# Transformer block: convolution and attention mixer, then product-key expert layer

A Trainium2 kernel in raw Bass, and a series of changes to it. Each change is traced through the code, then its result is given.

The kernel takes 256 tokens through a mixer of gated convolution and eight attention heads, an output projection, and an expert layer that picks experts by product keys. The sync engine streams 128-row weight blocks into the four slots of `raw`; the scalar engine makes a high part in `hi`, and GpSimd or the vector engine subtracts to make `lo`, so that the tensor engine sums high and low products in PSUM. During the eight held rows, 64 groups of four tokens build one-hot operands with `hot_ready`, `hot_weighted` and `hot_weighted_act`, and the tensor engine multiplies them into `routed`. Order between engines, and between most dependent operations of one engine, is set by explicit semaphore counts such as `block_used`, `proj_taken`, `turned_taken` and `act_step`.

## The inputs

The reference program's inputs, by name, type and shape:

~~~text
x: float32 [1, 256, 1024]
norm_mix_g: float32 [1, 1024]
w_in: float32 [1, 1024, 3072]
conv_w: float32 [1, 3, 512]
norm_conv_out_g: float32 [1, 512]
norm_attn_out_g: float32 [1, 512]
w_out: float32 [1, 1024, 1024]
norm_ffn_g: float32 [1, 1024]
peer_w_query: float32 [1, 1024, 2048]
peer_sub_keys1: float32 [1, 8, 128, 128]
peer_sub_keys2: float32 [1, 8, 128, 128]
peer_down: float32 [1, 16384, 1024]
peer_up: float32 [1, 16384, 1024]
final_norm_g: float32 [1024]
~~~

## The kernel

This version passes the check below. Parts that the changes do not touch are left out, as marked.

~~~python
import concourse.bass as bass
from concourse import mybir
from contextlib import ExitStack
P = 128
T = 256
TT = T // P
D = 1024
KC = D // P
HEADS, HD = 8, 64
NKEYS = 128
PH, TOPK = 8, 16
EPS = 1e-6
NEG = -1e30
LOWEST = -3.4e38
QK0, V0, CONV0, WOUT0, WQ0, DOWN0 = 0, 8, 12, 24, 32, 48
EARLY = 32
HELD = 8
AHEAD = EARLY + HELD
HELD0 = DOWN0 + EARLY
PAIR0 = DOWN0 + AHEAD
PAIRS = NKEYS - AHEAD
UP0 = PAIR0 + 2 * PAIRS
BLOCKS = UP0 + AHEAD
RING = 4
POOL0 = WQ0 + RING
MIXED_LO = UP0 + RING
QUAD = 4
GROUPS = T // QUAD
SPAN = GROUPS // HELD
BY_POOL = QUAD - 2
HIGH_AT = (1, 2)
LOW_AT = (4, 5, 6, 7)
LOOK = 2
(ACT_V, ACT_ROOT_MIXER, ACT_EXP, ACT_PICKED) = range(1, 5)
(X_MIXED, X_MIXED_B, PICKED_SCORES) = range(1, 4)
NORM_X, NORM_X_MIXED, NORM_FINAL = range(3)
SPLIT_X, SPLIT_MIXER, SPLIT_X_MIXED = 0, 4, 12
PE_NORMS, PE_PICKED = range(1, 3)
DVE_PICKED = 62
def split_by_pool(n):
    if CONV0 <= n < WOUT0 or POOL0 <= n < PAIR0:
        return True
    return n < MIXED_LO and n % 2 == 0
POOL_SPLITS = [sum(split_by_pool(m) for m in range(n + 1)) for n in range(BLOCKS)]
def pool_splits(n):
    return POOL_SPLITS[n]
def raw_use(n):
    if n < HELD0:
        return n // RING + 1
    if n < PAIR0:
        return HELD0 // RING + (n - HELD0) // 2 + 1
    return HELD0 // RING + (HELD // 2 if n % RING < 2 else 0) + (n - PAIR0) // RING + 1
def dve_splits(n):
    return n + 1 - POOL_SPLITS[n]
def block_kernel(nc, x, stream, keys, columns, consts, final_g, x_mixed_dram, out):
    f32, f32r, u32, bf16 = mybir.dt.float32, mybir.dt.float32r, mybir.dt.uint32, mybir.dt.bfloat16
    ALU, ACT, AX = mybir.AluOpType, mybir.ActivationFunctionType, mybir.AxisListType
    ctx = ExitStack()
    with ctx:
        def sb(name, shape, dt=f32):
            return ctx.enter_context(nc.sbuf_tensor(name, shape, dt))
        def sem(name):
            return ctx.enter_context(nc.semaphore(name))
# ... lines 64 to 80 left out
        stats = sb("stats", [P, 60])
        def view(at, *shape):
            n = 1
            for s in shape:
                n *= s
            v = big[:, at:at + n]
            if len(shape) == 2:
                v = v.rearrange("p (a b) -> p a b", b=shape[1])
            if len(shape) == 3:
                v = v.rearrange("p (a b c) -> p a b c", b=shape[1], c=shape[2])
            return v
# ... lines 92 to 129 left out
        hot_j += [hi[:, 2, b * QUAD * NKEYS:(b + 1) * QUAD * NKEYS].rearrange("p (u n) -> p u n", n=NKEYS)
                  for b in range(2)]
        root, rstd, eps = stats[:, 2:4], stats[:, 4:6], stats[:, 48:49]
        root_mixer, rstd_mixer = stats[:, 50:54], stats[:, 54:58]
        sumsq = stats[:, 6:12].rearrange("p (a t) -> p a t", t=TT)
        neg_max = stats[:, 12:16].rearrange("p (a t) -> p a t", t=2)
        prob_sum = stats[:, 16:20].rearrange("p (a t) -> p a t", t=2)
        prob_inv = stats[:, 20:24].rearrange("p (a t) -> p a t", t=2)
        gate_sum = stats[:, 24:40]
        scales = stats[:, 6:6 + 2 * SPAN * (QUAD - BY_POOL)].rearrange("p (a g u) -> p a g u", g=SPAN, u=QUAD - BY_POOL)
        g_mix, g_out, g_ffn = cols[:, 0:8], cols[:, 8:16], cols[:, 16:24]
        conv_w = cols[:, 24:36].rearrange("p (c w) -> p c w", w=3)
        acc = ctx.enter_context(nc.psum_tensor("acc", [P, 4, 512], f32))
        front = ctx.enter_context(nc.psum_tensor("front", [P, 4, 512], f32))
        work, proj = [front[:, b, :] for b in range(2)], [front[:, 2 + b, :] for b in range(2)]
        def acc_view(k):
            return acc[:, k // 2, (k % 2) * T:(k % 2 + 1) * T]
        def held_view(r, b):
            return acc[:, :, :].rearrange("p a n -> p (a n)")[:, bass.ds(r * T + b * HELD // 2 * T, T)]
        def mixer_hi(c):
            return w_hi[:, c, :] if c < 2 else act_hi[:, c, :]
        def mixer_lo(c):
            return w_lo[:, c, :] if c < 2 else act_lo[:, c, :]
# ... lines 153 to 203 left out
        w_ready = sem("w_ready")
        w_hi_ready = sem("w_hi_ready")
        w_lo_ready = sem("w_lo_ready")
        block = ctx.enter_context(nc.Block())
        def wait_low(eng, n):
            if split_by_pool(n):
                eng.wait_ge(lo_by_pool, pool_splits(n))
            else:
                eng.wait_ge(lo_by_dve, dve_splits(n))
        def piece(g, groups):
            q = groups.index(g)
            return slice(q * D // len(groups), (q + 1) * D // len(groups))
        @block.sync
        def _(sp):
            def load(n, s):
                sp.dma_start(raw[:, s, :], stream[bass.ds(n, 1), :, :].rearrange("a p n -> (a p) n")
                             ).then_inc(raw_loaded[s], 16)
            def refill(first, last, waits):
                with sp.Fori(0, (last - first) // RING) as r:
                    for s in range(RING):
                        semaphore, start, step = waits(s)
                        sp.wait_ge(semaphore, r * step + start)
                        load(r * RING + (first + s), s)
            def taking_turns(first):
                def waits(s):
                    n = first - RING + s
                    if s % 2 == 0:
                        return lo_by_pool, pool_splits(n), 2
                    return lo_by_dve, dve_splits(n), 2
                return waits
            for t in range(TT):
                sp.dma_start(x_sb[:, t, :], x[t * P:(t + 1) * P, :]).then_inc(x_loaded[t], 16)
            for s in range(RING):
                load(s, s)
            refill(RING, CONV0 + RING, taking_turns(RING))
            sp.dma_start(keys_sb, keys.rearrange("p (h n) -> p h n", n=NKEYS)).then_inc(keys_loaded, 16)
            refill(CONV0 + RING, WOUT0 + RING, lambda s: (lo_by_pool, pool_splits(CONV0 + s), RING))
            refill(WOUT0 + RING, POOL0 + RING, taking_turns(WOUT0 + RING))
            refill(POOL0 + RING, HELD0, lambda s: (lo_by_pool, pool_splits(POOL0 + s), RING))
            for s in range(2):
                wait_low(sp, HELD0 - RING + s)
                load(HELD0 + s, s)
            for n in range(HELD0 + 2, PAIR0 + 2):
                wait_low(sp, n - 2)
                load(n, n % 2)
            sp.wait_ge(router_ready, GROUPS)
            for s in (2, 3):
                load(PAIR0 + s, s)
            refill(PAIR0 + RING, MIXED_LO + RING, taking_turns(PAIR0 + RING))
            rest = BLOCKS - 2 * RING
            def by_dve(first):
                return lambda s: (lo_by_dve, dve_splits(first - RING + s), RING)
            refill(MIXED_LO + RING, rest, by_dve(MIXED_LO + RING))
            sp.wait_ge(w_lo_ready, 28)
            sp.dma_start(final_gain, final_g.partition_broadcast(P)).then_inc(gain_loaded, 16)
            sp.dma_start(x_again, x_mixed_dram.rearrange("(t p) n -> p t n", p=P)).then_inc(x_reloaded, 16)
            refill(rest, BLOCKS, by_dve(rest))
            for t in range(TT):
                sp.wait_ge(result_ready, t + 1)
                sp.dma_start(out[t * P:(t + 1) * P, :], result[:, t, :]).then_inc(out_stored, 16)
            sp.wait_ge(out_stored, 16 * TT)
        @block.gpsimd
        def _(pool):
            def split(n, s):
                pool.wait_ge(hi_ready, n + 1)
                pool.tensor_tensor(lo[:, s, :], raw[:, s, :], hi[:, s, :].bitcast(f32),
                                   ALU.subtract).then_inc(lo_by_pool, 1)
            def every_other(first, last):
                with pool.Fori(0, (last - first) // RING) as r:
                    for s in (0, 2):
                        split(r * RING + (first + s), s)
            def every(first, last):
                with pool.Fori(0, (last - first) // RING) as r:
                    for s in range(RING):
                        split(r * RING + (first + s), s)
            every_other(QK0, CONV0)
            every(CONV0, WOUT0)
            every_other(WOUT0, POOL0)
            every(POOL0, HELD0)
            split(HELD0, 0)
            pool.wait_ge(act_step, ACT_PICKED)
            with pool.Fori(0, HELD // RING) as r:
                for b in range(RING):
                    for g in range(SPAN):
                        at = RING * SPAN * r + (b * SPAN + g)
                        pool.wait_ge(hot_ready, at + 1)
                        weight = picked_T[:, 1, bass.ds(at * QUAD, BY_POOL)]
                        pool.tensor_tensor(hot_w[:, g % RING, 0:BY_POOL, :],
                                           hot_i[:, g % RING, :, 0:BY_POOL].rearrange("p n u -> p u n"),
                                           weight.unsqueeze(2).to_broadcast([P, BY_POOL, NKEYS]),
                                           ALU.mult).then_inc(hot_weighted, 1)
                        if g in LOW_AT:
                            if g == LOW_AT[0]:
                                pool.wait_ge(hi_ready, r * RING + (HELD0 + b + 2))
                            s, part = (b + 1) % 2, piece(g, LOW_AT)
                            done = pool.tensor_tensor(lo[:, s, part], raw[:, s, part], hi[:, s, part].bitcast(f32),
                                                      ALU.subtract)
                            if g == LOW_AT[-1]:
                                done.then_inc(lo_by_pool, 1)
            split(PAIR0 + 2, 2)
            every_other(PAIR0 + RING, MIXED_LO)
        @block.scalar
        def _(act):
            def high(n, s, loaded=None):
                act.wait_ge(raw_loaded[s], 16 * raw_use(n) if loaded is None else loaded)
                act.activation(hi[:, s, :], raw[:, s, :], ACT.Copy).then_inc(hi_ready, 1)
            def highs(first, r, s):
                high(None, s, r * 16 + 16 * raw_use(first + s))
            def norm(which, source, scratch, waits):
                for t in range(TT):
                    act.wait_ge(*waits[t])
                    act.activation(scratch(t), source(t), ACT.Square,
                                   accum_out=sumsq[:, which, t:t + 1]).then_inc(squares_summed, 1)
                    act.wait_ge(squares_summed, TT * which + t + 1)
                    act.activation(root[:, t:t + 1], sumsq[:, which, t:t + 1], ACT.Sqrt, bias=eps,
                                   scale=1.0 / D).then_inc(root_ready, 1)
            def transposed_high(gains, first):
                for k in range(KC):
                    act.wait_ge(turned, first + k // 2 + 1)
                    done = act.activation(act_hi[:, k, :], acc_view(k), ACT.Copy, scale=gains[:, k:k + 1])
                    if k % 2:
                        done.then_inc(act_high, 1)
            act.preload_act_table(ACT.Sqrt)
            act.dma_start(ident[:, :], consts[:, 0:128]).then_inc(ident_loaded, 16)
            act.dma_start(cols[:, :], columns).then_inc(cols_loaded, 16)
            act.dma_start(iota[:, :], consts[:, 128:256]).then_inc(consts_loaded, 16)
            act.dma_start(consts_front, consts[:, 256:768]).then_inc(consts_loaded, 16)
            act.wait_ge(eps_ready, 1)
            norm(NORM_X, lambda t: x_sb[:, t, :], lambda t: square_x[:, t, :], [(x_loaded[t], 16) for t in range(TT)])
# ... lines 333 to 338 left out
            with act.Fori(0, (V0 - QK0) // RING) as r:
                for s in range(RING):
                    act.wait_ge(block_used, r * RING + (s + 1))
                    act.activation(qk_T[:, bass.ds(r * RING + s, 1), :], proj[s % 2][:, 0:T].unsqueeze(1),
                                   ACT.Copy).then_inc(proj_taken, 1)
                    highs(RING, r, s)
            for n in range(V0, CONV0):
                act.wait_ge(block_used, n + 1)
                if n == CONV0 - 1:
                    act.activation(v_sb, acc[:, 0:2, :], ACT.Copy).then_inc(act_step, 1)
                high(n + RING, n % RING)
            def mixer_high(c):
                if c < 4:
                    act.wait_ge(conv_taken, 2 * c + 2)
                act.activation(mixer_hi(c), mixer_T[:, c, :], ACT.Copy, scale=g_out[:, c:c + 1]).then_inc(act_high, 1)
            for st in range(WOUT0 - CONV0):
                n, c = CONV0 + st, st // 3
                act.wait_ge(block_used, n + 1)
                if st % 3 == 0:
                    if c >= 2:
                        act.wait_ge(conv_taken, 2 * (c - 2) + 1)
                    act.activation(c_gate[:, c % 2, :], proj[n % 2][:, 0:T], ACT.Copy).then_inc(proj_taken, 1)
                if 2 <= st < HEADS + 2:
                    h = st - 2
                    act.wait_ge(turned_ready, h + 1)
                    if h >= 2:
                        act.wait_ge(head_ready, h - 1)
                    act.activation(probs_T[:, h % 2, :], acc[:, 2 + h % 2, 0:384], ACT.Copy
                                   ).then_inc(turned_taken, 1)
                if st < HEADS:
                    b = st % 2
                    act.wait_ge(masked_ready, st + 1)
                    if st >= 2:
                        act.wait_ge(turned_ready, st - 1)
                    act.activation(probs[:, b, 0:P], masked[:, b, 0:P], ACT.Exp,
                                   bias=neg_max[:, b, 0:1], accum_out=prob_sum[:, b, 0:1])
                    act.activation(probs[:, b, P:384], masked[:, b, P:384], ACT.Exp,
                                   bias=neg_max[:, b, 1:2], accum_out=prob_sum[:, b, 1:2]
                                   ).then_inc(exp_ready, 1)
                if 3 <= st < HEADS + 3 and st % 2 == 0:
                    h = st - 3
                    act.wait_ge(head_ready, h + 1)
                    act.activation(mixer_T[:, 4 + h // 2, :], acc[:, (h // 2) % 2, 0:T], ACT.Copy)
                    act.activation(mixer_sq[:, 4 + h // 2, :], acc[:, (h // 2) % 2, 0:T], ACT.Square
                                   ).then_inc(heads_taken, 1)
                high(n + RING, n % RING)
                if st == HEADS:
                    act.preload_act_table(ACT.Sqrt)
                if st >= WOUT0 - CONV0 - 2:
                    mixer_high(st - (WOUT0 - CONV0 - 2))
            for c in range(2, KC):
                mixer_high(c)
            for c in range(4):
                act.activation(mixer_sq[:, c, :], mixer_T[:, c, :], ACT.Square).then_inc(conv_squared, 1)
            for k in range(KC - 1):
                act.wait_ge(block_used, WOUT0 + k + 1)
                high(WOUT0 + RING + k, k % RING)
                if k == 2:
                    act.wait_ge(pe_step, PE_NORMS)
                    act.activation(root_mixer, work[0][:, 0:2 * TT], ACT.Sqrt, bias=eps,
                                   scale=1.0 / 512).then_inc(act_step, 1)
            norm(NORM_X_MIXED, lambda t: x_mixed[:, t, :], lambda t: square_x[:, t, :],
                 [(dve_ready, X_MIXED + t) for t in range(TT)])
            act.dma_start(x_mixed_dram.rearrange("(t p) n -> p t n", p=P), x_mixed).then_inc(x_spilled, 16)
            transposed_high(g_ffn, KC // 2)
            act.wait_ge(block_used, WQ0)
            high(WQ0 + RING - 1, RING - 1)
            def key_scores_out(q):
                for t in range(TT):
                    act.wait_ge(key_scores, TT * q + t + 1)
                    act.activation(scores[:, t, 4 * q:4 * q + 4, :],
                                   work[t][:, :].rearrange("p (h n) -> p h n", n=NKEYS),
                                   ACT.Copy).then_inc(key_scores_taken, 1)
            for k in range(DOWN0 - WQ0):
                act.wait_ge(block_used, WQ0 + k + 1)
                act.activation(query_T[:, k, :], proj[k % 2][:, 0:T], ACT.Copy).then_inc(proj_taken, 1)
                high(WQ0 + k + RING, k % RING)
                if k >= 6 and k % 4 == 2:
# ... lines 417 to 425 left out
            for s in range(RING):
                i = EARLY - RING + s
                act.wait_ge(block_used, DOWN0 + i + 1)
                act.activation(experts[:, i, :], proj[s % 2][:, 0:T], ACT.Gelu).then_inc(proj_taken, 1)
                if s == 0:
                    high(HELD0, 0)
                    act.wait_ge(dve_ready, PICKED_SCORES)
                    act.activation(picked[:, 2], picked[:, 2], ACT.Exp).then_inc(act_step, 1)
                    act.preload_act_table(ACT.Gelu)
                if s == RING - 2:
                    act.wait_ge(pe_step, PE_PICKED)
                    act.activation(picked_i[:, :], work[0][:, 0:T], ACT.Copy)
                    act.activation(picked_T[:, 0, :], work[0][:, T:2 * T], ACT.Copy)
                    act.activation(picked_T[:, 1, :], work[1][:, 0:T], ACT.Copy).then_inc(act_step, 1)
            act.wait_ge(x_spilled, 16)
            def weight(g, s, scale):
                act.wait_ge(hot_ready, g + 1)
                for u in range(BY_POOL, QUAD):
                    done = act.activation(hot_w[:, s, u, :], hot_i[:, s, :, u], ACT.Copy,
                                          scale=scale[:, u - BY_POOL:u - BY_POOL + 1])
                done.then_inc(hot_weighted_act, 1)
            def held_row(r, b, last=False):
                count = SPAN - LOOK if last else SPAN
                ahead = picked_T[:, 1, bass.ds(r * (2 * SPAN * QUAD) + (b * SPAN + LOOK) * QUAD, count * QUAD)]
                act.activation(scales[:, b, 0:count], ahead.rearrange("p (g u) -> p g u", u=QUAD)[:, :, BY_POOL:QUAD],
                               ACT.Copy).then_inc(scales_ready, 1)
                act.wait_ge(scales_ready, r * 2 + (b + 1))
                for g in range(SPAN):
                    at = r * (2 * SPAN) + (b * SPAN + g)
                    if g in HIGH_AT:
                        slot, part = (b + 1) % 2, piece(g, HIGH_AT)
                        if g == HIGH_AT[0]:
                            act.wait_ge(raw_loaded[slot], r * 16 + 16 * raw_use(HELD0 + b + 1))
                        done = act.activation(hi[:, slot, part], raw[:, slot, part], ACT.Copy)
                        if g == HIGH_AT[-1]:
                            done.then_inc(hi_ready, 1)
                    if g < count:
                        weight(at + LOOK, (g + LOOK) % RING, scales[:, b, g, :])
                    act.wait_ge(router_ready, at + 1)
                    act.activation(experts[:, EARLY:NKEYS, bass.ds(at * QUAD, QUAD)]
                                   .rearrange("p i u -> p u i"),
                                   routed[g % RING].rearrange("p (u i) -> p u i", i=NKEYS)[:, :, EARLY:NKEYS],
                                   ACT.Copy).then_inc(router_act, 1)
                act.wait_ge(block_used, r * 2 + (HELD0 + b + 1))
                act.activation(held_view(r, b), held_view(r, b), ACT.Gelu).then_inc(proj_taken, 1)
            for g in range(LOOK):
                weight(g, g, picked_T[:, 1, g * QUAD + BY_POOL:g * QUAD + QUAD])
            with act.Fori(0, HELD // 2 - 1) as r:
                for b in range(2):
                    held_row(r, b)
            held_row(HELD // 2 - 1, 0)
            held_row(HELD // 2 - 1, 1, True)
            high(PAIR0 + 1, 1)
            def weight_high(m, b, ready):
                act.wait_ge(w_ready, ready)
                act.activation(w_hi[:, b, :].unsqueeze(1), experts[:, m, :], ACT.Copy).then_inc(w_hi_ready, 1)
            for b in range(2):
                weight_high(slice(b, b + 1), b, b + 1)
            for s in (2, 3):
                high(PAIR0 + s, s)
            with act.Fori(0, PAIRS // 2) as r:
                for b in range(2):
                    act.wait_ge(block_used, r * 4 + (PAIR0 + 2 * b + 1))
                    act.wait_ge(w_ready, r * 2 + (AHEAD + b - 1))
                    act.activation(gelu_ring[:, b, :], proj[b][:, 0:T], ACT.Gelu).then_inc(proj_taken, 1)
                    highs(PAIR0 + RING, r, 2 * b)
# ... lines 492 to 507 left out
        def _(dve):
            chain = [0]
            def link(done):
                chain[0] += 1
                done.then_inc(dve_step, 1)
                dve.wait_ge(dve_step, chain[0])
            def low(n, s):
                dve.wait_ge(hi_ready, n + 1)
                dve.tensor_tensor(lo[:, s, :], raw[:, s, :], hi[:, s, :].bitcast(f32),
                                  ALU.subtract).then_inc(lo_by_dve, 1)
            def scaled(which, source):
                for t in range(TT):
                    dve.wait_ge(root_ready, TT * which + t + 1)
                    link(dve.reciprocal(rstd[:, t:t + 1], root[:, t:t + 1]))
                    dve.tensor_scalar(x_scaled[:, t, :], source[:, t, :], rstd[:, t:t + 1], None,
                                      ALU.mult).then_inc(scaled_ready, 1)
            def transposed_low(gains, first):
                for k in range(KC):
                    dve.wait_ge(act_high, first + k // 2 + 1)
                    done = dve.scalar_tensor_tensor(act_lo[:, k, :], acc_view(k), gains[:, k:k + 1],
                                                    act_hi[:, k, :].bitcast(f32), ALU.mult, ALU.subtract)
                    if k % 2:
                        done.then_inc(act_split, 1)
# ... lines 531 to 538 left out
            def mixer_low_part(c):
                dve.wait_ge(act_high, SPLIT_MIXER + c + 1)
                dve.scalar_tensor_tensor(mixer_lo(c), mixer_T[:, c, :], g_out[:, c:c + 1],
                                         mixer_hi(c).bitcast(f32), ALU.mult, ALU.subtract).then_inc(act_split, 1)
            dve.wait_ge(consts_loaded, 32)
            for st in range(WOUT0 - CONV0 + 1):
                n, c = CONV0 + st, st // 3
                if 1 <= st <= HEADS:
# ... lines 547 to 551 left out
                    dve.tensor_scalar(probs[:, b, P:384], probs[:, b, P:384], prob_inv[:, b, 1:2], None,
                                      ALU.mult).then_inc(probs_ready, 1)
                if st == WOUT0 - CONV0:
                    break
# ... lines 556 to 567 left out
                if st % 3 == 2:
                    dve.wait_ge(block_used, n + 1)
                    dve.tensor_tensor(mixer_T[:, c, :], proj[n % 2][:, 0:T], taps[:, c % 2, 2, :],
                                      ALU.mult).then_inc(conv_taken, 1)
                if st < HEADS:
                    b = st % 2
# ... lines 574 to 596 left out
            def normed(t, half, banks, added):
                return dve.scalar_tensor_tensor(
                    x_mixed[:, t, :].rearrange("p (a n) -> p a n", a=2), banks[:, 2 * t:2 * t + 2, :],
                    rstd_mixer[:, half * TT + t:half * TT + t + 1],
                    added[:, t, :].rearrange("p (a n) -> p a n", a=2), ALU.mult, ALU.add)
# ... lines 602 to 615 left out
            def step(done):
                taken[0] += 1
                done.then_inc(topk_step, 1)
                return taken[0]
            def top16(values, left, best, at, rows):
                first = [step(dve.max(best[:, h, 0:8], values[:, h, :])) for h in range(rows)]
                for h in range(rows):
                    dve.wait_ge(topk_step, first[h])
                    step(dve.max_index(at[:, h, 0:8], best[:, h, 0:8], values[:, h, :]))
                rest = []
# ... lines 626 to 631 left out
                for h in range(rows):
                    dve.wait_ge(topk_step, second[h])
                    last = step(dve.max_index(at[:, h, 8:16], best[:, h, 8:16], left[:, h, :]))
                dve.wait_ge(topk_step, last)
            for q in range(4):
                for t in range(TT):
# ... lines 638 to 673 left out
            def hots(g, s):
                group = bass.ds(g * QUAD, QUAD)
                dve.tensor_tensor(hot_j[s], iota[:, :].unsqueeze(1).to_broadcast([P, QUAD, NKEYS]),
                                  picked_T[:, 0, group].unsqueeze(2).to_broadcast([P, QUAD, NKEYS]), ALU.is_equal)
                dve.tensor_tensor(hot_i[:, s], iota_quad[:, :, :],
                                  picked_i[:, group].unsqueeze(1).to_broadcast([P, NKEYS, QUAD]),
                                  ALU.is_equal).then_inc(hot_ready, 1)
            def rows_in_place(g, s):
                dve.wait_ge(router_act, g + 1)
                rows = experts[:, 0:EARLY, bass.ds(g * QUAD, QUAD)].rearrange("p i u -> p u i")
                return dve.tensor_tensor(rows, routed[s].rearrange("p (u i) -> p u i", i=NKEYS)[:, :, 0:EARLY],
                                         rows, ALU.mult)
            link(dve.tensor_copy(iota_quad[:, :, :], iota[:, :].unsqueeze(2).to_broadcast([P, NKEYS, QUAD])))
            dve.wait_ge(act_step, ACT_PICKED)
            dve.wait_ge(lo_by_pool, pool_splits(HELD0 - 1))
            for s in range(RING):
                hots(s, s)
# ... lines 691 to 693 left out
                    hots(r * RING + (RING + s), s)
            for s in range(RING - 1):
                rows_in_place(GROUPS - RING + s, s)
            rows_in_place(GROUPS - 1, RING - 1).then_inc(w_ready, EARLY)
            def weight_low(m, b, ready):
                dve.wait_ge(w_hi_ready, ready)
                dve.tensor_tensor(w_lo[:, b, :].unsqueeze(1), experts[:, m, :],
                                  w_hi[:, b, :].bitcast(f32).unsqueeze(1), ALU.subtract).then_inc(w_lo_ready, 1)
            dve.wait_ge(proj_taken, 28 + AHEAD)
            rows = experts[:, EARLY:AHEAD, :].rearrange("p (r b) t -> p b r t", b=2)
            held = acc[:, :, :].rearrange("p a n -> p (a n)").rearrange("p (b r t) -> p b r t", b=2, t=T)
            dve.tensor_tensor(rows, held, rows, ALU.mult).then_inc(w_ready, HELD)
            low(PAIR0 + 1, 1)
            for b in range(2):
                weight_low(slice(b, b + 1), b, b + 1)
            low(PAIR0 + 3, 3)
            with dve.Fori(0, PAIRS // 2) as r:
                for b in range(2):
                    dve.wait_ge(proj_taken, r * 2 + (28 + AHEAD + b + 1))
                    row = experts[:, bass.ds(r * 2 + (AHEAD + b), 1), :]
                    dve.tensor_tensor(row, row, gelu_ring[:, b, :].unsqueeze(1), ALU.mult).then_inc(w_ready, 1)
                    weight_low(bass.ds(r * 2 + (b + 2), 1), b, r * 2 + (b + 3))
                    low(r * RING + (PAIR0 + RING + 2 * b + 1), 2 * b + 1)
# ... lines 717 to 724 left out
            for t in range(TT):
                dve.wait_ge(root_ready, TT * NORM_FINAL + t + 1)
                link(dve.reciprocal(rstd[:, t:t + 1], root[:, t:t + 1]))
                dve.scalar_tensor_tensor(result[:, t, :], acc[:, 2 * t:2 * t + 2, :].rearrange("p a n -> p (a n)"),
                                         rstd[:, t:t + 1], final_gain, ALU.mult, ALU.mult).then_inc(result_ready, 1)
        @block.tensor
        def _(pe):
            def rows_product(s, target, split=None):
                for k in range(KC):
                    if split is not None and k % 2 == 0:
                        pe.wait_ge(act_split, split + k // 2 + 1)
                    part = slice(k * P, (k + 1) * P)
                    pe.matmul(target, hi[:, s, part], act_hi[:, k, :], start=(k == 0), stop=False)
                    pe.matmul(target, hi[:, s, part], act_lo[:, k, :], start=False, stop=False)
                    done = pe.matmul(target, lo[:, s, part], act_hi[:, k, :], start=False, stop=(k == KC - 1))
                return done
            def token_product(left_hi, left_lo, right, target, width, start, stop, tiles=range(TT)):
                for t in tiles:
                    part = slice(t * P, (t + 1) * P)
                    for left, rights in ((left_hi, (hi, lo)), (left_lo, (hi,))):
                        for r in rights:
                            for half in range(width):
                                done = pe.matmul(target(t, half), left[:, part], right(r, half),
                                                 start=start and left is left_hi and r is hi,
                                                 stop=stop and left is left_lo)
                return done
            def transposes(which):
                for t in range(TT):
                    pe.wait_ge(scaled_ready, TT * which + t + 1)
                    for k in range(KC):
                        done = pe.transpose(acc_view(k)[:, t * P:(t + 1) * P],
                                            x_scaled[:, t, k * P:(k + 1) * P], ident[:, :])
                        if t == TT - 1 and k % 2:
                            done.then_inc(turned, 1)
            pe.wait_ge(ident_loaded, 16)
            transposes(NORM_X)
            for n in range(QK0, V0):
                wait_low(pe, n)
                if n >= 2:
                    pe.wait_ge(proj_taken, n - 1)
                rows_product(n % RING, proj[n % 2][:, 0:T], SPLIT_X if n == 0 else None).then_inc(block_used, 1)
            for n in range(V0, CONV0):
                wait_low(pe, n)
# ... lines 768 to 774 left out
            for st in range(WOUT0 - CONV0):
# ... lines 776 to 794 left out
                if 2 <= st < HEADS + 2:
                    h = st - 2
                    pe.wait_ge(probs_ready, h + 1)
                    if h >= 2:
                        pe.wait_ge(turned_taken, h - 1)
                    for b in range(3):
                        done = pe.transpose(acc[:, 2 + h % 2, b * P:(b + 1) * P],
                                            probs[:, h % 2, b * P:(b + 1) * P], ident[:, :])
                    done.then_inc(turned_ready, 1)
                if 3 <= st < HEADS + 3:
                    h = st - 3
                    pe.wait_ge(turned_taken, h + 1)
                    if h == 0:
                        pe.wait_ge(act_step, ACT_V)
                    if h >= 4 and h % 2 == 0:
                        pe.wait_ge(heads_taken, h // 2 - 1)
                    rows = slice(HD * (h % 2), HD * (h % 2) + HD)
                    target = acc[rows, (h // 2) % 2, :]
                    vh = v_sb[:, :, h * HD:(h + 1) * HD]
                    pe.matmul(target[:, 0:P], vh[:, 0, :], probs_T[:, h % 2, 0:P], start=True, stop=True)
                    pe.matmul(target[:, P:T], vh[:, 0, :], probs_T[:, h % 2, P:2 * P], start=True, stop=False)
                    pe.matmul(target[:, P:T], vh[:, 1, :], probs_T[:, h % 2, 2 * P:384], start=False,
                              stop=True).then_inc(head_ready, 1)
            def mixer_sums():
                pe.wait_ge(consts_loaded, 32)
                pe.wait_ge(sums_ready, 1)
                for half in range(2):
                    for t in range(TT):
                        at = half * TT + t
                        done = pe.matmul(work[0][:, at:at + 1], square_sums[:, half, t * P:(t + 1) * P],
                                         ones[:, 0:1], start=True, stop=True)
                done.then_inc(pe_step, 1)
            pe.wait_ge(heads_taken, 4)
            for n in range(WOUT0, WQ0):
                wait_low(pe, n)
                s, c = n % RING, n - WOUT0
                pe.wait_ge(act_split, SPLIT_MIXER + c + 1)
                if c == 4:
                    pe.wait_ge(act_step, ACT_ROOT_MIXER)
                banks = front if c >= 4 else acc
                for t in range(TT):
                    done = token_product(mixer_hi(c), mixer_lo(c),
                                         lambda r, half: r[:, s, half * 512:(half + 1) * 512],
                                         lambda t, half: banks[:, 2 * t + half, :], 2, c % 4 == 0, c % 4 == 3, [t])
                    if c == KC - 1 and t < TT - 1:
                        done.then_inc(tile_projected, 1)
                done.then_inc(block_used, 1)
                if c == 2:
                    mixer_sums()
            transposes(NORM_X_MIXED)
            def key_products(q):
                pe.wait_ge(proj_taken, 12 + 4 * q + 4)
                for t in range(TT):
                    if q:
                        pe.wait_ge(key_scores_taken, TT * (q - 1) + t + 1)
                    for h in range(4):
                        row = 4 * q + h
                        done = pe.matmul(work[t][:, h * NKEYS:(h + 1) * NKEYS],
                                         query_T[:, row, t * P:(t + 1) * P], keys_sb[:, row, :],
                                         start=True, stop=True)
                    done.then_inc(key_scores, 1)
# ... lines 856 to 869 left out
            for s in range(RING):
                if s == RING - 1:
# ... lines 872 to 876 left out
                    done.then_inc(pe_step, 1)
                pe.wait_ge(lo_by_pool, pool_splits(HELD0 - RING + s))
                pe.wait_ge(proj_taken, 28 + EARLY - RING + s - 1)
                rows_product(s, proj[s % 2][:, 0:T]).then_inc(block_used, 1)
            with pe.Fori(0, HELD // RING) as r:
                for b in range(RING):
                    for g in range(SPAN):
                        if g == 0:
                            pe.wait_ge(lo_by_pool, r * RING + pool_splits(HELD0 + b))
                            pe.wait_ge(proj_taken, r * RING + (28 + EARLY + b - 1))
                        part, row = slice(g * P, (g + 1) * P), held_view(r * 2 + b // 2, b % 2)
                        pe.matmul(row, hi[:, b % 2, part], act_hi[:, g, :], start=(g == 0), stop=False)
# ... lines 889 to 893 left out
                        s = g % RING
                        pe.wait_ge(hot_weighted, RING * SPAN * r + (b * SPAN + g + 1))
                        pe.wait_ge(hot_weighted_act, RING * SPAN * r + (b * SPAN + g + 1))
                        for u in range(QUAD):
                            done = pe.matmul(routed[s][:, u * NKEYS:(u + 1) * NKEYS],
                                             hot_j[s][:, u, :].bitcast(f32), hot_w[:, s, u, :],
                                             start=True, stop=True)
                        done.then_inc(router_ready, 1)
            def up(s, b, stop=False, tiles=range(TT), start=False):
                return token_product(w_hi[:, b, :], w_lo[:, b, :],
                                     lambda r, half: r[:, s, half * 512:(half + 1) * 512],
                                     lambda t, half: acc[:, 2 * t + half, :], 2, start, stop, tiles)
            pe.wait_ge(w_ready, EARLY)
            def pair(r, b, first=False):
                pe.wait_ge(lo_by_pool, r * 2 + pool_splits(PAIR0 + 2 * b))
                pe.wait_ge(proj_taken, r * 2 + (28 + AHEAD + b - 1))
                rows_product(2 * b, proj[b][:, 0:T]).then_inc(block_used, 1)
                pe.wait_ge(lo_by_dve, r * 2 + dve_splits(PAIR0 + 2 * b + 1))
                pe.wait_ge(w_lo_ready, r * 2 + (b + 1))
                if first:
                    pe.wait_ge(w_ready, AHEAD)
                up(2 * b + 1, b, start=first).then_inc(block_used, 1)
            pair(0, 0, True)
            pair(0, 1)
# ... lines 918 to 934 left out
            for s in range(RING):
# ... lines 936 to 939 left out
                else:
                    for t in range(TT):
                        up(s, s % 2, True, [t]).then_inc(total_ready, 1)
def columns_of(w, first, count):
    part = w[:, first:first + count * P].reshape(KC, P, count, P)
    return part.transpose(2, 1, 0, 3).reshape(count, P, D)
def kernel(x, norm_mix_g, w_in, conv_w, norm_conv_out_g, norm_attn_out_g, w_out, norm_ffn_g, peer_w_query,
# ... lines 947 to 968 left out
    def column(g):
        return np.asarray(g).reshape(-1, P).T
# ... lines 971 to 976 left out
    consts = np.concatenate([np.eye(P), np.tile(n, (P, 1)), future, np.zeros((P, P)), future, np.ones((P, P))],
# ... lines 978 to 983 left out
    args = [nc.dram_tensor(f"in_{k}", a.shape, mybir.dt.from_np(a.dtype), kind="ExternalInput").ap()
            for k, a in arrays.items()]
    args.append(nc.dram_tensor("x_mixed_dram", (T, D), mybir.dt.float32, kind="Internal").ap())
    args.append(nc.dram_tensor("out_x", (T, D), mybir.dt.float32, kind="ExternalOutput").ap())
# ... lines 988 to 991 left out
~~~

## The check

Each version is built for the chip and then run in the instruction-level simulator with its race detector on. The run must end, and the outputs must be finite and agree with the reference within bounds. A version can fail by a data race (a PSUM bank conflict among them), a semaphore race, a deadlock, NaN or inf, wrong values, a read of memory that it has not written, or a refusal by the build. The simulator fills memory that was never written with NaN and refuses most reads of bytes that still belong to an earlier tile.

## Change 1, to the kernel above

~~~diff
--- before.py
+++ after.py
@@ -28,8 +28,8 @@
 GROUPS = T // QUAD
 SPAN = GROUPS // HELD
 BY_POOL = QUAD - 2
-HIGH_AT = (1, 2)
-LOW_AT = (4, 5, 6, 7)
+HIGH_AT = (2, 4)
+LOW_AT = (6, 7)
 LOOK = 2
 (ACT_V, ACT_ROOT_MIXER, ACT_EXP, ACT_PICKED) = range(1, 5)
 (X_MIXED, X_MIXED_B, PICKED_SCORES) = range(1, 4)
@@ -444,11 +444,12 @@
                     done = act.activation(hot_w[:, s, u, :], hot_i[:, s, :, u], ACT.Copy,
                                           scale=scale[:, u - BY_POOL:u - BY_POOL + 1])
                 done.then_inc(hot_weighted_act, 1)
-            def held_row(r, b, last=False):
-                count = SPAN - LOOK if last else SPAN
-                ahead = picked_T[:, 1, bass.ds(r * (2 * SPAN * QUAD) + (b * SPAN + LOOK) * QUAD, count * QUAD)]
-                act.activation(scales[:, b, 0:count], ahead.rearrange("p (g u) -> p g u", u=QUAD)[:, :, BY_POOL:QUAD],
-                               ACT.Copy).then_inc(scales_ready, 1)
+            def take_scales(r, b, count):
+                first = r * (2 * SPAN * QUAD) + (b * SPAN + LOOK) * QUAD
+                ahead = picked_T[:, 1, bass.ds(first, count * QUAD)].rearrange("p (g u) -> p g u", u=QUAD)
+                act.activation(scales[:, b % 2, 0:count], ahead[:, :, BY_POOL:QUAD], ACT.Copy
+                               ).then_inc(scales_ready, 1)
+            def held_row(r, b, count=SPAN, next_count=SPAN):
                 act.wait_ge(scales_ready, r * 2 + (b + 1))
                 for g in range(SPAN):
                     at = r * (2 * SPAN) + (b * SPAN + g)
@@ -459,6 +460,8 @@
                         done = act.activation(hi[:, slot, part], raw[:, slot, part], ACT.Copy)
                         if g == HIGH_AT[-1]:
                             done.then_inc(hi_ready, 1)
+                    if g == SPAN // 2 and next_count:
+                        take_scales(r, b + 1, next_count)
                     if g < count:
                         weight(at + LOOK, (g + LOOK) % RING, scales[:, b, g, :])
                     act.wait_ge(router_ready, at + 1)
@@ -468,13 +471,14 @@
                                    ACT.Copy).then_inc(router_act, 1)
                 act.wait_ge(block_used, r * 2 + (HELD0 + b + 1))
                 act.activation(held_view(r, b), held_view(r, b), ACT.Gelu).then_inc(proj_taken, 1)
+            take_scales(0, 0, SPAN)
             for g in range(LOOK):
                 weight(g, g, picked_T[:, 1, g * QUAD + BY_POOL:g * QUAD + QUAD])
             with act.Fori(0, HELD // 2 - 1) as r:
                 for b in range(2):
                     held_row(r, b)
-            held_row(HELD // 2 - 1, 0)
-            held_row(HELD // 2 - 1, 1, True)
+            held_row(HELD // 2 - 1, 0, SPAN, SPAN - LOOK)
+            held_row(HELD // 2 - 1, 1, SPAN - LOOK, 0)
             high(PAIR0 + 1, 1)
             def weight_high(m, b, ready):
                 act.wait_ge(w_ready, ready)
~~~

The scales of each held row are copied half a row ahead by a new `take_scales`, whose first call precedes the first `weight` calls, and the `HIGH_AT` and `LOW_AT` pieces move to later groups. Two things are to be checked: whether `take_scales(0, 0, SPAN)` runs only once `picked_T` is complete, and whether each half of `scales` is rewritten only after its last read by `weight`.

`picked_T[:, 1, :]` is written by the scalar engine at `s == RING - 2`, raising `act_step` to `ACT_PICKED`, 4. Behind it on that queue come one more `block_used` wait, a Gelu, `act.wait_ge(x_spilled, 16)` and `take_scales(0, 0, SPAN)`, which reads from columns 8 to 39 of that row. The awaited block, early row 31, was issued on `proj_taken` 28 + 32 - 4 + 3 - 1 = 58, the Gelu of row 29 at s = 1, before the copy. `x_spilled` belongs to a DMA issued long before. The wait that covers the copy is `act.wait_ge(hot_ready, g + 1)` in `weight`, since `hots` follows `dve.wait_ge(act_step, ACT_PICKED)`; it now stands after the read. The Trainium skill's page "VectorE: DVE Perf Modes" says that AWS's compiler treats a same-engine read-after-write as needing a semaphore.

A half of `scales` is last read in row R - 1 at g = 7, for group 8R + 1. The scalar engine awaits `router_ready` 8R + 2 at g = 1 of row R and rewrites the half at g = 4, so that reuse is ordered.

The first read of `picked_T` races with its write.

Verdict: it fails with a data race.

Result: the version failed with a data race.

~~~text
RaceCondition: Single-core race (core 0)
READ(picked_T) without proper synchronization with prior op WRITE(picked_T) which is Activation instruction #227, but this READ is only synchronized with Activation instructions through #223.
Prior Instruction I-1409 : ACT Activation out=[dt.float32@picked_T_set+256:[[512, 128], [1, 256]]] in=[dt.float32@front_set+512:[[2048, 128], [1, 256]], 0, 1, 0] func=ActivationFunctionType.Copy  update:S[act_step]++1
Current Instruction I-1413 : ACT Activation wait:S[x_spilled]>=16 out=[dt.float32@stats_set+6:[[60, 128], [1, 16]]] in=[dt.float32@picked_T_set+266:[[512, 128], [4, 8], [1, 2]], 0, 1, 0] func=ActivationFunctionType.Copy  update:S[scales_ready]++1
~~~

## Change 2, to the kernel above

This one passes the check and is taken as given; a later change starts from it.

~~~diff
--- before.py
+++ after.py
@@ -816,13 +816,13 @@
                     pe.matmul(target[:, P:T], vh[:, 1, :], probs_T[:, h % 2, 2 * P:384], start=False,
                               stop=True).then_inc(head_ready, 1)
             def mixer_sums():
-                pe.wait_ge(consts_loaded, 32)
-                pe.wait_ge(sums_ready, 1)
+                pe.wait_ge(conv_squared, 4)
                 for half in range(2):
                     for t in range(TT):
                         at = half * TT + t
-                        done = pe.matmul(work[0][:, at:at + 1], square_sums[:, half, t * P:(t + 1) * P],
-                                         ones[:, 0:1], start=True, stop=True)
+                        for c in range(4):
+                            done = pe.matmul(work[0][:, at:at + 1], mixer_sq[:, 4 * half + c, t * P:(t + 1) * P],
+                                             ones[:, 0:1], start=(c == 0), stop=(c == 3))
                 done.then_inc(pe_step, 1)
             pe.wait_ge(heads_taken, 4)
             for n in range(WOUT0, WQ0):
@@ -839,7 +839,7 @@
                     if c == KC - 1 and t < TT - 1:
                         done.then_inc(tile_projected, 1)
                 done.then_inc(block_used, 1)
-                if c == 2:
+                if c == 1:
                     mixer_sums()
             transposes(NORM_X_MIXED)
             def key_products(q):
~~~

## Change 3, on top of change 2

~~~diff
--- before.py
+++ after.py
@@ -28,8 +28,8 @@
 GROUPS = T // QUAD
 SPAN = GROUPS // HELD
 BY_POOL = QUAD - 2
-HIGH_AT = (1, 2)
-LOW_AT = (4, 5, 6, 7)
+HIGH_AT = (2, 4)
+LOW_AT = (6, 7)
 LOOK = 2
 (ACT_V, ACT_ROOT_MIXER, ACT_EXP, ACT_PICKED) = range(1, 5)
 (X_MIXED, X_MIXED_B, PICKED_SCORES) = range(1, 4)
@@ -444,11 +444,12 @@
                     done = act.activation(hot_w[:, s, u, :], hot_i[:, s, :, u], ACT.Copy,
                                           scale=scale[:, u - BY_POOL:u - BY_POOL + 1])
                 done.then_inc(hot_weighted_act, 1)
-            def held_row(r, b, last=False):
-                count = SPAN - LOOK if last else SPAN
-                ahead = picked_T[:, 1, bass.ds(r * (2 * SPAN * QUAD) + (b * SPAN + LOOK) * QUAD, count * QUAD)]
-                act.activation(scales[:, b, 0:count], ahead.rearrange("p (g u) -> p g u", u=QUAD)[:, :, BY_POOL:QUAD],
-                               ACT.Copy).then_inc(scales_ready, 1)
+            def take_scales(r, b, count):
+                first = r * (2 * SPAN * QUAD) + (b * SPAN + LOOK) * QUAD
+                ahead = picked_T[:, 1, bass.ds(first, count * QUAD)].rearrange("p (g u) -> p g u", u=QUAD)
+                act.activation(scales[:, b % 2, 0:count], ahead[:, :, BY_POOL:QUAD], ACT.Copy
+                               ).then_inc(scales_ready, 1)
+            def held_row(r, b, count=SPAN, next_count=SPAN):
                 act.wait_ge(scales_ready, r * 2 + (b + 1))
                 for g in range(SPAN):
                     at = r * (2 * SPAN) + (b * SPAN + g)
@@ -459,6 +460,8 @@
                         done = act.activation(hi[:, slot, part], raw[:, slot, part], ACT.Copy)
                         if g == HIGH_AT[-1]:
                             done.then_inc(hi_ready, 1)
+                    if g == SPAN // 2 and next_count:
+                        take_scales(r, b + 1, next_count)
                     if g < count:
                         weight(at + LOOK, (g + LOOK) % RING, scales[:, b, g, :])
                     act.wait_ge(router_ready, at + 1)
@@ -470,11 +473,12 @@
                 act.activation(held_view(r, b), held_view(r, b), ACT.Gelu).then_inc(proj_taken, 1)
             for g in range(LOOK):
                 weight(g, g, picked_T[:, 1, g * QUAD + BY_POOL:g * QUAD + QUAD])
+            take_scales(0, 0, SPAN)
             with act.Fori(0, HELD // 2 - 1) as r:
                 for b in range(2):
                     held_row(r, b)
-            held_row(HELD // 2 - 1, 0)
-            held_row(HELD // 2 - 1, 1, True)
+            held_row(HELD // 2 - 1, 0, SPAN, SPAN - LOOK)
+            held_row(HELD // 2 - 1, 1, SPAN - LOOK, 0)
             high(PAIR0 + 1, 1)
             def weight_high(m, b, ready):
                 act.wait_ge(w_ready, ready)
~~~

A new `take_scales` fetches each held row's scales half a row early, with its first call after the opening `weight` calls, and the `HIGH_AT` and `LOW_AT` pieces move to later groups. Two things are to be checked: whether `picked_T` and the `stats` columns under `scales` are settled before the first `take_scales`, and whether `hi_ready` and `lo_by_pool` can always advance under the new group positions.

`weight(0, ...)` and `weight(1, ...)` await `hot_ready` 1 and 2. `hots` raises it behind `dve.wait_ge(act_step, ACT_PICKED)`, and the copy of `picked_T[:, 1, :]` is what brings `act_step` to 4. `take_scales(0, 0, SPAN)` comes after both calls, so `picked_T` is complete. It writes `stats` columns 6 to 21, over `sumsq`, `neg_max`, `prob_sum` and the start of `prob_inv`, whose readers raised `root_ready`, `exp_ready` and `probs_ready` phases earlier. Half 1, which reaches `gate_sum`, is first written at g = 4 of row 0, behind `router_ready` 4, when finished gates already weight groups.

The high pieces at g = 2 and 4 cover 2 x 512 columns, and the second raises `hi_ready`. To reach g = 4 the scalar engine needs `router_ready` through g = 3, hence `hot_weighted` through g = 3. GpSimd issues those before its `hi_ready` wait at g = 6. Its two halves at g = 6 and 7 then raise `lo_by_pool`, which the tensor engine awaits only at g = 0 of the next row. `scales_ready` is 1 before row 0 and gains one in each row but the last, matching each row's wait.

Verdict: it passes the check.

Result: the version passed the check.

## Change 4, on top of change 3

~~~diff
--- before.py
+++ after.py
@@ -375,13 +375,20 @@
                     act.activation(probs[:, b, P:384], masked[:, b, P:384], ACT.Exp,
                                    bias=neg_max[:, b, 1:2], accum_out=prob_sum[:, b, 1:2]
                                    ).then_inc(exp_ready, 1)
+                high(n + RING, n % RING)
+                if 2 <= st < HEADS + 2:
+                    h = st - 2
+                    act.wait_ge(turned_ready, h + 1)
+                    if h >= 2:
+                        act.wait_ge(head_ready, h - 1)
+                    act.activation(probs_T[:, h % 2, :], acc[:, 2 + h % 2, 0:384], ACT.Copy
+                                   ).then_inc(turned_taken, 1)
                 if 3 <= st < HEADS + 3 and st % 2 == 0:
                     h = st - 3
                     act.wait_ge(head_ready, h + 1)
                     act.activation(mixer_T[:, 4 + h // 2, :], acc[:, (h // 2) % 2, 0:T], ACT.Copy)
                     act.activation(mixer_sq[:, 4 + h // 2, :], acc[:, (h // 2) % 2, 0:T], ACT.Square
                                    ).then_inc(heads_taken, 1)
-                high(n + RING, n % RING)
                 if st == HEADS:
                     act.preload_act_table(ACT.Sqrt)
                 if st >= WOUT0 - CONV0 - 2:
@@ -393,7 +400,7 @@
             for k in range(KC - 1):
                 act.wait_ge(block_used, WOUT0 + k + 1)
                 high(WOUT0 + RING + k, k % RING)
-                if k == 2:
+                if k == 1:
                     act.wait_ge(pe_step, PE_NORMS)
                     act.activation(root_mixer, work[0][:, 0:2 * TT], ACT.Sqrt, bias=eps,
                                    scale=1.0 / 512).then_inc(act_step, 1)
@@ -820,13 +827,13 @@
                     pe.matmul(target[:, P:T], vh[:, 1, :], probs_T[:, h % 2, 2 * P:384], start=False,
                               stop=True).then_inc(head_ready, 1)
             def mixer_sums():
-                pe.wait_ge(conv_squared, 4)
+                pe.wait_ge(consts_loaded, 32)
+                pe.wait_ge(sums_ready, 1)
                 for half in range(2):
                     for t in range(TT):
                         at = half * TT + t
-                        for c in range(4):
-                            done = pe.matmul(work[0][:, at:at + 1], mixer_sq[:, 4 * half + c, t * P:(t + 1) * P],
-                                             ones[:, 0:1], start=(c == 0), stop=(c == 3))
+                        done = pe.matmul(work[0][:, at:at + 1], square_sums[:, half, t * P:(t + 1) * P],
+                                         ones[:, 0:1], start=True, stop=True)
                 done.then_inc(pe_step, 1)
             pe.wait_ge(heads_taken, 4)
             for n in range(WOUT0, WQ0):
@@ -843,7 +850,7 @@
                     if c == KC - 1 and t < TT - 1:
                         done.then_inc(tile_projected, 1)
                 done.then_inc(block_used, 1)
-                if c == 1:
+                if c == 2:
                     mixer_sums()
             transposes(NORM_X_MIXED)
             def key_products(q):
~~~

A block copying `acc` into `probs_T` is added after an earlier `high`, the block before the exponentials staying; `mixer_sums` reads `square_sums` after the third block, and `root_mixer` is taken at `k == 1`. Two things are to be checked: whether the wait for `PE_NORMS` at `k == 1` can always be met, and whether `turned_taken` stays in step with the heads whose copies are finished.

At `k == 1` the scalar engine has passed `block_used` WOUT0 + 2 and then waits for `PE_NORMS`, which `mixer_sums` raises behind the block c = 2. That block is n = 26, whose high part was written at n = 22, st = 10. Its mixer chunk's high part comes from `mixer_high(2)`, ahead of the `k` loop. So block 26 needs nothing that the scalar engine issues after `k == 1`. This phase is also reached only after the heads.

`turned_taken` is raised twice per head, once by the copy before the exponentials and once by the copy after `high`. At st = 2 the first copy of head 0 makes it 1. The tensor engine's product for head 0, in its step 3, is guarded by `pe.wait_ge(turned_taken, h + 1)`, a wait for 1, so it may start reading `probs_T[:, 0, 0:P]` at once. The scalar engine still has its second copy of head 0 to run into that buffer. That copy waits for `turned_ready` 1, already met, and for h = 0 it skips the `head_ready` wait. The write and the matmul's read have no order, and the count runs a whole copy ahead.

Verdict: it fails with a data race.

Result: the version failed with a data race.

~~~text
RaceCondition: Single-core race (core 0)
WRITE(big) without proper synchronization with prior op READ(big) which is PE instruction #367, but this WRITE is only synchronized with PE instructions through #337.
Prior Instruction I-3393 :  PE Matmult wait:S[act_step]>=1 out=[dt.float32@acc_set:[[2048, 64], [1, 128]]] in=[dt.float32@big_set+8704:[[32768, 128], [1, 128]], dt.float32@big_set+2048:[[32768, 128], [1, 64]]] start_tensor_calc=True stop_tensor_calc=True tile_size=(128, 64) tile_position=(0, 0) 
Current Instruction I-1096 : ACT Activation wait:S[turned_ready]>=1 out=[dt.float32@big_set+8704:[[32768, 128], [1, 384]]] in=[dt.float32@acc_set+1024:[[2048, 128], [1, 384]], 0, 1, 0] func=ActivationFunctionType.Copy  update:S[turned_taken]++1
~~~
